# Intra-chunk score blocks of the recurrent layer: packed PSUM layout, smaller masks, batched masking and a two-buffer score tile

A Trainium2 kernel in Tile, reviewed for correctness before it was run.

## The reference

~~~python
import jax, jax.numpy as jnp
from jax import lax
import numpy as np
D_MODEL = 1024
BATCH = 1
SEQ = 1024
DEPTH = 2
DEC_BATCH = 1
DEC_SEQ = 32
PAST_LEN = 256
CHUNK = 64
N_A_LAYERS = DEPTH // 2
N_B_LAYERS = DEPTH - N_A_LAYERS
A_EXPAND = 128
A_HEADS = D_MODEL // A_EXPAND
A_DK = A_EXPAND
A_DV = D_MODEL // A_HEADS
B_HEAD_DIM = 64
B_Q_HEADS = D_MODEL // B_HEAD_DIM
B_KV_HEADS = 4
B_GROUP = B_Q_HEADS // B_KV_HEADS
WINDOW = 128
WIN_CHUNKS = WINDOW // CHUNK
D_FF = -(-8 * D_MODEL // (3 * 256)) * 256
ROPE_THETA = 10000.0
NORM_EPS = 1e-6
kernel_name = "hgrn2_yoco_swa_sink_stream_step"
F32 = jnp.float32
def rms_norm(x, w):
    xf = x.astype(F32)
    y = xf * lax.rsqrt(jnp.mean(xf * xf, axis=-1, keepdims=True) + NORM_EPS)
    return (y * w.astype(F32)).astype(x.dtype)
def rope(x, pos):
    half = x.shape[-1] // 2
    inv = ROPE_THETA ** (-jnp.arange(half, dtype=F32) / half)
    ang = pos.astype(F32)[:, None] * inv[None, :]
    cos = jnp.cos(ang)[:, None, :]
    sin = jnp.sin(ang)[:, None, :]
    xf = x.astype(F32)
    x1, x2 = xf[..., :half], xf[..., half:]
    return jnp.concatenate([x1 * cos - x2 * sin, x2 * cos + x1 * sin], axis=-1).astype(x.dtype)
def hgrn2_block(S, blk):
    q, k, v, lf = blk
    L = q.shape[1]
    b = jnp.cumsum(lf, axis=1)
    o_inter = jnp.einsum('blhk,bhkv->blhv', q * jnp.exp(b), S)
    causal = jnp.tril(jnp.ones((L, L), dtype=bool))
    e = b[:, :, None] - b[:, None, :]
    decay = jnp.exp(jnp.where(causal[None, :, :, None, None], e, -jnp.inf))
    scores = jnp.einsum('btshk,bshk->bhts', decay * q[:, :, None], k)
    o_intra = jnp.einsum('bhts,bshv->bthv', scores, v)
    b_last = b[:, -1]
    S_new = jnp.exp(b_last)[..., None] * S + jnp.einsum(
        'bshk,bshv->bhkv', k * jnp.exp(b_last[:, None] - b), v)
    return S_new, o_inter + o_intra
def hgrn2_scan(q, k, v, lf, S0, block_len):
    B, T = q.shape[:2]
    n = T // block_len
    def split(a):
        return a.reshape(B, n, block_len, *a.shape[2:]).swapaxes(0, 1)
    S, o = lax.scan(hgrn2_block, S0, (split(q), split(k), split(v), split(lf)))
    o = o.swapaxes(0, 1).reshape(B, T, A_HEADS, A_DV)
    return o, S
def hgrn2_mixer(h, w_in, lb, g_norm, w_out, S0, block_len):
    B, T, _ = h.shape
    q, f, i, g = jnp.split(h @ w_in, 4, axis=-1)
    lbf = lb.astype(F32)
    forget = lbf + (1.0 - lbf) * jax.nn.sigmoid(f.astype(F32))
    lf = jnp.log(forget)
    inp = 1.0 - forget
    shp = (B, T, A_HEADS, A_DK)
    o, S = hgrn2_scan(jax.nn.silu(q.astype(F32)).reshape(shp), inp.reshape(shp),
                      i.astype(F32).reshape(B, T, A_HEADS, A_DV), lf.reshape(shp),
                      S0.astype(F32), block_len)
    o = rms_norm(o, g_norm) * jax.nn.silu(g.astype(F32)).reshape(B, T, A_HEADS, A_DV)
    return o.reshape(B, T, D_MODEL).astype(h.dtype) @ w_out, S
def sink_attention(q, k, v, sinks, valid):
    s = jnp.einsum('bnqkgd,bnskd->bnkgqs', q.astype(F32), k.astype(F32)) * (B_HEAD_DIM ** -0.5)
    s = jnp.where(valid[None, :, None, None, None, :], s, -jnp.inf)
    sink = sinks.astype(F32).reshape(1, 1, B_KV_HEADS, B_GROUP, 1, 1)
    m = jnp.maximum(jnp.max(s, axis=-1, keepdims=True), sink)
    p = jnp.exp(s - m)
    denom = jnp.sum(p, axis=-1, keepdims=True) + jnp.exp(sink - m)
    return jnp.einsum('bnkgqs,bnskd->bnqkgd', p / denom, v.astype(F32))
def window_attention_prompt(q, k, v, sinks):
    B, T = q.shape[:2]
    n = T // CHUNK
    qb = q.reshape(B, n, CHUNK, B_KV_HEADS, B_GROUP, B_HEAD_DIM)
    def band(a):
        ap = jnp.pad(a, ((0, 0), (WIN_CHUNKS * CHUNK, 0), (0, 0), (0, 0)))
        ap = ap.reshape(B, n + WIN_CHUNKS, CHUNK, B_KV_HEADS, B_HEAD_DIM)
        return jnp.concatenate([ap[:, j:j + n] for j in range(WIN_CHUNKS + 1)], axis=2)
    key_pos = (jnp.arange(n)[:, None] - WIN_CHUNKS) * CHUNK + jnp.arange((WIN_CHUNKS + 1) * CHUNK)[None, :]
    o = sink_attention(qb, band(k), band(v), sinks, key_pos >= 0)
    return o.reshape(B, T, B_Q_HEADS * B_HEAD_DIM)
def window_attention_sample(q, k_all, v_all, sinks):
    B, T = q.shape[:2]
    Lk = k_all.shape[1]
    o = sink_attention(q.reshape(B, 1, T, B_KV_HEADS, B_GROUP, B_HEAD_DIM),
                       k_all[:, None], v_all[:, None], sinks, jnp.ones((1, Lk), dtype=bool))
    return o.reshape(B, T, B_Q_HEADS * B_HEAD_DIM)
def run_trunk(x, pos, hgrn_state, cache_k, cache_v, block_len,
              norm_mix_pre, norm_mix_post, norm_ffn_pre, norm_ffn_post, w_ffn_in, w_ffn_out,
              w_a_in, a_lower_bound, a_out_norm, w_a_out, kv_norm, w_kv, w_b_q, b_sinks, w_b_out):
    B, T, _ = x.shape
    lower = jnp.cumsum(jax.nn.softmax(a_lower_bound.astype(F32), axis=0), axis=0)
    new_states = []
    k_attn = v_attn = None
    for layer in range(DEPTH):
        h = rms_norm(x, norm_mix_pre[layer])
        if layer < N_A_LAYERS:
            mix, S = hgrn2_mixer(h, w_a_in[layer], lower[layer], a_out_norm[layer], w_a_out[layer],
                                 hgrn_state[layer], block_len)
            new_states.append(S.astype(x.dtype))
        else:
            if layer == N_A_LAYERS:
                k, v = jnp.split(rms_norm(x, kv_norm) @ w_kv, 2, axis=-1)
                k = rope(k.reshape(B, T, B_KV_HEADS, B_HEAD_DIM), pos)
                v = v.reshape(B, T, B_KV_HEADS, B_HEAD_DIM)
                if cache_k is None:
                    k_attn, v_attn = k, v
                else:
                    k_attn = jnp.concatenate([cache_k.astype(k.dtype), k], axis=1)
                    v_attn = jnp.concatenate([cache_v.astype(v.dtype), v], axis=1)
            j = layer - N_A_LAYERS
            q = rope((h @ w_b_q[j]).reshape(B, T, B_Q_HEADS, B_HEAD_DIM), pos)
            if cache_k is None:
                o = window_attention_prompt(q, k_attn, v_attn, b_sinks[j])
            else:
                o = window_attention_sample(q, k_attn, v_attn, b_sinks[j])
            mix = o.astype(x.dtype) @ w_b_out[j]
        x = x + rms_norm(mix, norm_mix_post[layer])
        hf = rms_norm(x, norm_ffn_pre[layer])
        a, b = jnp.split(hf @ w_ffn_in[layer], 2, axis=-1)
        x = x + rms_norm((jax.nn.silu(a) * b) @ w_ffn_out[layer], norm_ffn_post[layer])
    return x, jnp.stack(new_states), k_attn[:, -WINDOW:], v_attn[:, -WINDOW:]
def setup_inputs(seed: int = 0) -> dict:
    key = jax.random.key(seed)
    ks = jax.random.split(key, 24)
    nrm = jax.random.normal
    D = D_MODEL
    QW = B_Q_HEADS * B_HEAD_DIM
    KVW = B_KV_HEADS * B_HEAD_DIM
    return {
        "x_prompt": nrm(ks[0], (BATCH, SEQ, D), F32),
        "x_sample": nrm(ks[1], (DEC_BATCH, DEC_SEQ, D), F32),
        "state_hgrn": 0.5 * nrm(ks[2], (N_A_LAYERS, DEC_BATCH, A_HEADS, A_DK, A_DV), F32),
        "cache_k": nrm(ks[3], (DEC_BATCH, WINDOW, B_KV_HEADS, B_HEAD_DIM), F32),
        "cache_v": nrm(ks[4], (DEC_BATCH, WINDOW, B_KV_HEADS, B_HEAD_DIM), F32),
        "norm_mix_pre": 1.0 + 0.05 * nrm(ks[5], (DEPTH, D), F32),
        "norm_mix_post": 1.0 + 0.05 * nrm(ks[6], (DEPTH, D), F32),
        "norm_ffn_pre": 1.0 + 0.05 * nrm(ks[7], (DEPTH, D), F32),
        "norm_ffn_post": 1.0 + 0.05 * nrm(ks[8], (DEPTH, D), F32),
        "w_ffn_in": nrm(ks[9], (DEPTH, D, 2 * D_FF), F32) * D ** -0.5,
        "w_ffn_out": nrm(ks[10], (DEPTH, D_FF, D), F32) * D_FF ** -0.5,
        "w_a_in": nrm(ks[11], (N_A_LAYERS, D, 4 * D), F32) * D ** -0.5,
        "a_lower_bound": 0.1 * nrm(ks[12], (DEPTH, D), F32),
        "a_out_norm": 1.0 + 0.05 * nrm(ks[13], (N_A_LAYERS, A_HEADS, A_DV), F32),
        "w_a_out": nrm(ks[14], (N_A_LAYERS, D, D), F32) * D ** -0.5,
        "kv_norm": 1.0 + 0.05 * nrm(ks[15], (D,), F32),
        "w_kv": nrm(ks[16], (D, 2 * KVW), F32) * D ** -0.5,
        "w_b_q": nrm(ks[17], (N_B_LAYERS, D, QW), F32) * D ** -0.5,
        "b_sinks": 0.5 * nrm(ks[18], (N_B_LAYERS, B_Q_HEADS), F32),
        "w_b_out": nrm(ks[19], (N_B_LAYERS, QW, D), F32) * QW ** -0.5,
    }
def reference(x_prompt, x_sample, state_hgrn, cache_k, cache_v,
              norm_mix_pre, norm_mix_post, norm_ffn_pre, norm_ffn_post, w_ffn_in, w_ffn_out,
              w_a_in, a_lower_bound, a_out_norm, w_a_out, kv_norm, w_kv, w_b_q, b_sinks, w_b_out):
    weights = (norm_mix_pre, norm_mix_post, norm_ffn_pre, norm_ffn_post, w_ffn_in, w_ffn_out,
               w_a_in, a_lower_bound, a_out_norm, w_a_out, kv_norm, w_kv, w_b_q, b_sinks, w_b_out)
    Bp, Tp, _ = x_prompt.shape
    Ts = x_sample.shape[1]
    pos_prompt = jnp.arange(Tp)
    pos_sample = PAST_LEN + jnp.arange(Ts)
    zero_state = jnp.zeros((N_A_LAYERS, Bp, A_HEADS, A_DK, A_DV), x_prompt.dtype)
    y_prompt, st_p, k_p, v_p = run_trunk(x_prompt, pos_prompt, zero_state, None, None, CHUNK, *weights)
    y_sample, st_s, k_s, v_s = run_trunk(x_sample, pos_sample, state_hgrn, cache_k, cache_v, Ts, *weights)
    return (y_prompt, y_sample, st_p, st_s, k_p, v_p, k_s, v_s)
_drawn_inputs = setup_inputs
def setup_inputs(seed=0):
    import zlib
    import numpy as np
    out = dict(_drawn_inputs(seed))
    spreads = {}
    factors = {'b_sinks': 8.0}
    for name, (base, spread) in spreads.items():
        noise = np.random.default_rng([zlib.crc32(name.encode()), seed]).standard_normal(out[name].shape)
        drawn = base * np.exp(spread * noise) if base else spread * noise
        out[name] = __import__('jax').numpy.asarray(drawn.astype(out[name].dtype))
    for name, factor in factors.items():
        out[name] = (out[name] * factor).astype(out[name].dtype)
    return out
~~~

## The kernel before

This version passed the check below.

Parts that the change does not touch are left out, as marked.

~~~python
import numpy as np
from contextlib import ExitStack, nullcontext
import concourse.bass as bass
import concourse.bacc as bacc
import concourse.tile as tile
from concourse import bass_utils, mybir
F32 = mybir.dt.float32
F32R = mybir.dt.float32r
BF16 = mybir.dt.bfloat16
I32 = mybir.dt.int32
U8 = mybir.dt.uint8
AF = mybir.ActivationFunctionType
ALU = mybir.AluOpType
AX = mybir.AxisListType
PSUM = bass.MemoryType.PSUM
D = 1024
KT = 8
NP = 1024
NS = 32
NT = NP + NS
BL = [(0, 384), (384, 384), (768, 288)]
NB = 3
EPS = 1e-6
NF = 22
FBLK = [2, 4, 4, 4, 4, 4]
NEG = -1.0e38
PV = {n: 8 * i for i, n in enumerate(
    ["mix_pre0", "mix_post0", "ffn_pre0", "ffn_post0", "mix_pre1", "mix_post1", "ffn_pre1", "ffn_post1",
     "kv", "a_out", "lb0", "lb1"])}
def _masks():
    s = np.arange(128)[:, None]
    m = np.zeros((128, 704), np.float32)
    def level(group, unit, off, cols):
        w = 0
        for G in range(128 // group):
            for (b, delta) in cols:
                for i in range(unit):
                    t = G * group + b * unit + i
                    ok = (s // group == G) & ((s % group) // unit == b - delta)
                    m[:, off + w] = ok[:, 0]
                    w += 1
        return off + w
    o = level(4, 1, 0, [(0, 0), (1, 0), (2, 0), (3, 0), (1, 1), (2, 1), (3, 1), (2, 2), (3, 2), (3, 3)])
    rest = [(1, 1), (2, 1), (3, 1), (2, 2), (3, 2), (3, 3)]
    o = level(16, 4, o, rest)
    o = level(64, 16, o, rest)
    assert o == 704
    return m
def build(nc, tc, I, O):
    ctx = ExitStack()
    mult, add, sub, mn = ALU.mult, ALU.add, ALU.subtract, ALU.min
    cp = ctx.enter_context(tc.tile_pool(name="cp", bufs=1))
    xp = ctx.enter_context(tc.tile_pool(name="xp", bufs=1))
    tp = ctx.enter_context(tc.tile_pool(name="tp", bufs=1))
    pm = ctx.enter_context(tc.tile_pool(name="pm", bufs=4, space=PSUM))
    wp = ctx.enter_context(tc.tile_pool(name="wp", bufs=1))
    def pool(name, side="left"):
        p = tc.tile_pool(name=name, bufs=1, reuse_waits="tile", side=side)
        return p, p.__enter__()
    def close(p):
        p.__exit__(None, None, None)
    def tt(tag, bufs):
        return tp.tile([128, 384], F32, tag=tag, name=tag, bufs=bufs)
    def mmps():
        return pm.tile([128, 512], F32, tag="mm", name="mm")
    def tmp(bufs=4):
        return tp.tile([128, 384], F32, tag="tmp", name="tmp", bufs=bufs)
    def wunit(src, scale=None, pieces=1):
        st = wp.tile([128, 1024], F32, tag="wst", name="wst", bufs=2)
        cuts = [slice(i * 1024 // pieces, (i + 1) * 1024 // pieces) for i in range(pieces)]
        for s in cuts:
            nc.sync.dma_start(st[:, s], src[:, s])
        wh = wp.tile([128, 1024], F32R, tag="wh", name="wh", bufs=4)
        wl = wp.tile([128, 1024], F32R, tag="wl", name="wl", bufs=4)
        if scale is not None:
            name, k0 = scale
            for k in range(4):
                s = slice(k * 256, k * 256 + 256)
                nc.scalar.activation(wh[:, s], st[:, s], AF.Copy, scale=pcol(name, k0 + k))
                nc.vector.scalar_tensor_tensor(wl[:, s], st[:, s], pcol(name, k0 + k), wh[:, s].bitcast(F32), mult, sub)
        else:
            for s in cuts:
                nc.scalar.copy(wh[:, s], st[:, s])
                nc.vector.tensor_tensor(wl[:, s], st[:, s], wh[:, s].bitcast(F32), sub)
        return wh, wl
    def wpair(arr, i, scale=None):
        return [wunit(arr[2 * i + k], None if scale is None else (scale, 4 * k)) for k in range(2)]
    first_units = [wunit(I["wfq"][0], pieces=2)]
    ident = cp.tile([128, 128], F32, name="ident")
    pv = cp.tile([128, 96], F32, name="pv")
    nc.sync.dma_start(pv, I["pv"])
    ones = cp.tile([128, 128], F32, name="ones")
    nc.vector.memset(ones, 1.0)
    def pcol(name, k):
        c = PV[name] + k
        return pv[:, c:c + 1]
    last_mm = [None]
    def mm_fm(ps, W, units, col, ah, al, nk=4, width=256, k_off=0):
        n = len(units) * nk * 3
        i = 0
        for u, (wh, wl) in enumerate(units):
            for k in range(nk):
                c = k * width + col
                h, l = wh[:, c:c + 128], wl[:, c:c + 128]
                a, b = ah(k_off + u * nk + k), al(k_off + u * nk + k)
                for (w, x) in ((h, a), (h, b), (l, a)):
                    last_mm[0] = nc.tensor.matmul(ps[:, :W], w, x, start=i == 0, stop=i == n - 1)
                    i += 1
    def mm_tm(ps, rows, units, xh, xl, t0):
        n = 24
        i = 0
        for u, (wh, wl) in enumerate(units):
            for k in range(4):
                h, l = wh[:, k * 256:k * 256 + 256], wl[:, k * 256:k * 256 + 256]
                kt = u * 4 + k
                a, b = xh[:, kt, t0:t0 + rows], xl[:, kt, t0:t0 + rows]
                for (x, w) in ((a, h), (b, h), (a, l)):
                    last_mm[0] = nc.tensor.matmul(ps[:rows, :256], x, w, start=i == 0, stop=i == n - 1)
                    i += 1
    def after_dense():
        return nullcontext() if last_mm[0] is None else tc.issue_after(last_mm[0].ins)
    def newton(dst, ss, n, cnt, wtag):
        v = tp.tile([128, n], F32, tag=wtag + "v", name="nv", bufs=2)
        t = tp.tile([128, n], F32, tag=wtag + "t", name="nt", bufs=2)
# ... lines 125 to 131 left out
    def newacc(b):
        acc = tt("acc", 3)
        if BL[b][1] < 384:
            nc.gpsimd.memset(acc[:, BL[b][1]:], 1.0)
        return acc
    def sq_acc(acc, W, src, first):
        if first:
            nc.scalar.activation(acc[:, :W], src, AF.Square)
        else:
            q = tmp()
            nc.scalar.activation(q[:, :W], src, AF.Square)
            nc.gpsimd.tensor_tensor(acc[:, :W], acc[:, :W], q[:, :W], add)
    def rstd(acc, r, ps=None):
        ps = mmps() if ps is None else ps
        with after_dense():
            for j in range(3):
                nc.tensor.matmul(ps[:, j:j + 1], acc[:, j * 128:(j + 1) * 128], ones[:, 0:1], start=True, stop=True)
        newton(r, ps[:, 0:3], 3, D, "n3")
    def rbcast(dst, r, W, ps=None):
        dm = tt("dm", 1).rearrange("p (a b) -> p a b", a=3)
        nc.vector.tensor_tensor(dm, ident.unsqueeze(1).broadcast_to([128, 3, 128]),
                                r.unsqueeze(2).broadcast_to([128, 3, 128]), mult)
        ps = mmps() if ps is None else ps
        with after_dense():
            nc.tensor.matmul(ps[:, :W], ones, dm.rearrange("p a b -> p (a b)")[:, :W], start=True, stop=True)
        nc.scalar.copy(dst[:, :W], ps[:, :W])
    def newx(b):
        W = BL[b][1]
        xh = xp.tile([128, KT, W], F32R, tag=f"xh{b}", name=f"xh{b}")
        xl = xp.tile([128, KT, W], F32R, tag=f"xl{b}", name=f"xl{b}")
        return xh, xl
    def put_x(b, k, src, xs, wname):
        W = BL[b][1]
        xh, xl = xs
        if wname is None:
            nc.scalar.copy(xh[:, k, :], src)
            nc.vector.tensor_tensor(xl[:, k, :], src, xh[:, k, :].bitcast(F32), sub)
        else:
            nc.scalar.activation(xh[:, k, :], src, AF.Copy, scale=pcol(wname, k))
            nc.vector.scalar_tensor_tensor(xl[:, k, :], src, pcol(wname, k), xh[:, k, :].bitcast(F32), mult, sub)
    def postnorm(b, mix, acc, w2, xold, wnext, spill, yout, done, more=None, fine=False):
        W = BL[b][1]
        xos = []
        def load():
            k = len(xos)
            if k < KT:
                xo = tt("xo", 2) if more is None or k % 5 < 2 else more()
                nc.sync.dma_start(xo[:, :W], xold[:, k, :])
                xos.append(xo)
        for _ in range(2 if more is None else 5):
            load()
        r2 = tp.tile([128, 3], F32, tag="r2", name="r2", bufs=2)
# ... lines 184 to 204 left out
        if yout is None:
            done(xs, None, None)
            yield
            r = cp.tile([128, 3], F32, tag=f"rt{b}", name=f"rt{b}")
            rstd(nacc, r)
            yield
            rb = cp.tile([128, W], F32, tag=f"rb{b}", name=f"rb{b}")
            rbcast(rb, r, W)
            done(xs, r, rb)
    def ffn(L, nx, post, wmix, w2, xold, wnext, spill, yout, res):
# ... lines 215 to 217 left out
        def fin_half(j, b, half):
            if j not in wu:
                wu[j] = wpair(I[f"wfi{L}"], j)
            if j not in gs:
                gs[j] = (gp.tile([128, NT], F32R, tag="gh", name="gh", bufs=5),
                         gp.tile([128, NT], F32R, tag="gl", name="gl", bufs=5))
            W = BL[b][1]
# ... lines 225 to 227 left out
            return ps
        def fin_ev(j, b, pa, pb):
            c0, W = BL[b]
            rb = nx[b][2]
# ... lines 232 to 258 left out
        mix = mp.tile([128, KT, NT], F32, tag="mix", name="mix")
        last = len(FBLK) - 1
        accs, ts = {}, {}
        def fout(fi, blocks):
            f = FBLK[fi]
            w = 1024 // f
            base = sum(FBLK[:fi])
            for u in range(f):
                unit = wunit(I[f"wfo{L}"][base + u])
                for m in range(w // 128):
                    k = u * (w // 128) + m
                    for b in blocks:
                        c0, W = BL[b]
                        ps = mmps()
                        mm_fm(ps, W, [unit], m * 128, lambda q: gs[base + q][0][:, c0:c0 + W],
                              lambda q: gs[base + q][1][:, c0:c0 + W], nk=f, width=w)
                        dst = mix[:, k, c0:c0 + W]
                        if fi == 0:
                            nc.scalar.copy(dst, ps[:, :W])
                        else:
                            nc.vector.tensor_tensor(dst, dst, ps[:, :W], add)
                        if fi == last:
                            if k == 0:
                                accs[b] = newacc(b)
                            sq_acc(accs[b], W, dst, k == 0)
                if fi == last and blocks[0] > 0:
                    for _ in range(steps[4 + u]):
                        step(blocks[0] - 1)
        def step(b):
            if b not in ts:
# ... lines 289 to 291 left out
                ts[b] = postnorm(b, mix[:, :, c0:c0 + W], accs[b], w2, xold[b], wnext,
                                 None if spill is None else spill[b], None if yout is None else yout[b], done,
                                 lambda: mp.tile([128, 384], F32, tag="xo", name="xo", bufs=3))
            next(ts[b], None)
# ... lines 296 to 325 left out
        step(2)
    xs0d = [tc.dram_tile([128, KT, W], F32, name=f"xsa{b}") for b, (_, W) in enumerate(BL)]
    xs1d = [tc.dram_tile([128, KT, W], F32, name=f"xsb{b}") for b, (_, W) in enumerate(BL)]
    xs2d = [tc.dram_tile([128, KT, W], F32, name=f"xsc{b}") for b, (_, W) in enumerate(BL)]
    xin = [I[f"x{b}"] for b in range(NB)]
    V, KE = nc.vector, nc.gpsimd
    xs, rts, rbs = [None] * NB, [None] * NB, [None] * NB
    lb = cp.tile([128, 8], F32, name="lb")
    oml = cp.tile([128, 8], F32, name="oml")
    l0, l1 = pv[:, PV["lb0"]:PV["lb0"] + 8], pv[:, PV["lb1"]:PV["lb1"] + 8]
    mx = cp.tile([128, 8], F32, name="mx")
    e0 = cp.tile([128, 8], F32, name="e0")
    e1 = cp.tile([128, 8], F32, name="e1")
# ... lines 339 to 351 left out
    def outproj(b, arr, pre, w2, xold, wnext, spill, fine=False):
        W = BL[b][1]
        oh, ol = os[b]
        mix = mbs[b].tile([128, KT, 384], F32, tag="mixb", name="mixb", bufs=1)
        acc = newacc(b)
        for k in range(KT):
# ... lines 358 to 360 left out
            mm_fm(ps, W, units, (k % 2) * 128, lambda q: oh[:, q, :], lambda q: ol[:, q, :])
            nc.scalar.copy(mix[:, k, :W], ps[:, :W])
            sq_acc(acc, W, mix[:, k, :W], k == 0)
            yield
# ... lines 365 to 370 left out
    with tc.tile_pool(name="hp", bufs=1) as hp, \
            tc.tile_pool(name="hps", bufs=1, space=PSUM) as hps:
        def ht(tag, bufs=2):
            return hp.tile([128, 384], F32, tag=tag, name=tag, bufs=bufs)
        def xload(b, mid=None):
            W = BL[b][1]
            xs[b] = newx(b)
            acc = newacc(b)
            if b < 2:
                xa = mb.tile([128, KT, 384], F32, tag="mixb", name="mixb", bufs=1)
            for k in range(KT):
                if k == 4 and mid is not None:
                    mid()
                if b < 2:
                    xo = xa[:, k, :]
                    if k % 2 == 0:
                        nc.sync.dma_start(xa[:, k:k + 2, :W], xin[b][:, k:k + 2, :])
                else:
                    xo = tt("xo", 2)
                    nc.sync.dma_start(xo[:, :W], xin[b][:, k, :])
                put_x(b, k, xo[:, :W], xs[b], "mix_pre0")
                sq_acc(acc, W, xo[:, :W], k == 0)
            yield
            r = rts[b] = cp.tile([128, 3], F32, tag=f"rt{b}", name=f"rt{b}")
            rstd(acc, r, hps.tile([128, 512], F32, tag="po", name="po", bufs=1) if b == 0 else None)
            yield
            rb = rbs[b] = cp.tile([128, W], F32, tag=f"rb{b}", name=f"rb{b}")
            rbcast(rb, r, W, hps.tile([128, 512], F32, tag="hs", name="hs", bufs=1) if b == 0 else None)
        xl0 = xload(0, lambda: first_units.append(wunit(I["wfq"][1])))
        next(xl0)
        nc.sync.dma_start(ident, I["ident"])
        msk = hp.tile([128, 704], U8, name="msk")
        for c in (0, 352):
            mf = tmp()
            nc.sync.dma_start(mf[:, :352], I["msk"][:, c:c + 352])
            nc.vector.tensor_copy(msk[:, c:c + 352], mf[:, :352])
        NAT = 6
        atp = [hp.tile([128, 128], F32, name=f"atp{i}") for i in range(NAT)]
        ats = hp.tile([32, 32], F32, name="ats")
        for t in atp + [ats]:
            nc.gpsimd.memset(t, 0.0)
        at_i = [0]
        vts, o_raw, ssq, r_o = {}, {}, {}, {}
        state = [hp.tile([128, 128], F32, name=f"state{h}") for h in range(8)]
        def vproj(p, b):
            units = wpair(I["wi"], p)
            W = BL[b][1]
            vt = vts[p, b] = hp.tile([128, 3, 256], F32, tag="vt", name="vt", bufs=2)
            for jl in range(3):
                rows = min(128, W - jl * 128)
                ps = mmps()
                mm_tm(ps, rows, units, xs[b][0], xs[b][1], jl * 128)
# ... lines 423 to 425 left out
        def gproj(p, b):
            units = wpair(I["wg"], p)
            W = BL[b][1]
            ro = hp.tile([128, 6], F32, tag="ro", name="ro", bufs=2)
            newton(ro, ssq[p, b], 6, 128, "n6")
            for jl in range(3):
# ... lines 432 to 434 left out
                sg = hp.tile([128, 256], F32, tag="sg", name="sg", bufs=2)
# ... lines 436 to 442 left out
        def stage_a(c, h, b):
            W = BL[b][1]
            Wp = 384 if W == 384 else 320
            units = first_units if h == b == 0 else wpair(I["wfq"], h)
            xh, xl = xs[b]
            c.update(h=h, b=b, W=W, Wp=Wp)
            c["F"] = Ft = ht("F", 1)
            c["K"] = Kt = ht("K")
            c["XX"] = XX = hp.tile([128, 96, 10], F32, tag="XX", name="XX", bufs=2)
            if Wp > W:
                nc.gpsimd.memset(Ft[:, W:Wp], 1.0)
                nc.gpsimd.memset(XX[:, W // 4:Wp // 4, 0:4], 0.0)
            pf = mmps()
            mm_fm(pf, W, units, 0, lambda k: xh[:, k, :], lambda k: xl[:, k, :])
# ... lines 457 to 463 left out
            rb = rbs[b]
            t = tmp()
            V.tensor_tensor(t[:, :W], pf[:, :W], rb[:, :W], mult)
            nc.scalar.activation(t[:, :W], t[:, :W], AF.Sigmoid)
            V.tensor_scalar(Ft[:, :W], t[:, :W], oml[:, h:h + 1], lb[:, h:h + 1], mult, add)
            nc.scalar.activation(Kt[:, :Wp], Ft[:, :Wp], AF.Copy, bias=1.0, scale=-1.0)
            t = tmp()
            t2 = tmp()
            V.tensor_tensor(t[:, :W], pq_[:, :W], rb[:, :W], mult)
            nc.scalar.activation(t2[:, :W], t[:, :W], AF.Sigmoid)
            V.tensor_tensor(XX[:, :W // 4, 0:4], t[:, :W].rearrange("p (g i) -> p g i", i=4),
                            t2[:, :W].rearrange("p (g i) -> p g i", i=4), mult)
        def stage_b(c):
            Wp = c["Wp"]
            Ft, Kt, XX = c["F"], c["K"], c["XX"]
            W4, W16, G = Wp // 4, Wp // 16, Wp // 64
            c["YY"] = YY = hp.tile([128, 24, 28], F32, tag="YY", name="YY", bufs=1)
            c["ZZ"] = ZZ = hp.tile([128, 6, 112], F32, tag="ZZ", name="ZZ", bufs=1)
            c["K4"], c["K16"], c["K64"], c["Q64"] = K4, K16, K64, Q64 = ht("K4"), ht("K16", 1), ht("K64"), ht("Q64")
            SF = hp.tile([128, 96, 2], F32, tag="SF", name="SF", bufs=1)
            D4 = hp.tile([128, 96], F32, tag="D4", name="D4", bufs=1)
            D16 = hp.tile([128, 24], F32, tag="D16", name="D16", bufs=1)
            c["D64"] = D64 = hp.tile([128, 6], F32, tag="D64", name="D64", bufs=2)
# ... lines 487 to 490 left out
            X = XX[:, :W4]
# ... lines 492 to 494 left out
            Y = YY[:, :W16]
            Xv = X.rearrange("p (a b) x -> p a b x", b=4)
            Fw = Ft[:, :Wp].rearrange("p (a b i) -> p a b i", b=4, i=4)
            for i, ix in enumerate((0, 4, 7, 9)):
                V.tensor_tensor(Y[:, :, i:16:4], Xv[:, :, :, ix], Fw[:, :, :, 0], mult)
            suffix(Fv, W4)
            Kv = Kt[:, :Wp].rearrange("p (g i) -> p g i", i=4)
            K4v = K4[:, :Wp].rearrange("p (g i) -> p g i", i=4)
            nc.scalar.copy(K4v[:, :, 3], Kv[:, :, 3])
            KE.tensor_tensor(K4v[:, :, 2], Kv[:, :, 2], Fv[:, :, 3], mult)
            KE.tensor_tensor(D4[:, :W4], Fv[:, :, 0], SF[:, :W4, 0], mult)
            KE.tensor_tensor(K4v[:, :, 0:2], Kv[:, :, 0:2], SF[:, :W4], mult)
            def level(n, u, Dt, src, q_out, k_in, k_out, D_out):
                Dv = Dt.rearrange("p (g i) -> p g i", i=4)
                V.tensor_tensor(src[:, :, 4 * u:6 * u].rearrange("p a (b i) -> p a b i", i=u),
                                src[:, :, 2 * u:4 * u].rearrange("p a (b i) -> p a b i", i=u),
                                Dv[:, :, 1:3].unsqueeze(3).broadcast_to([128, n, 2, u]), mult)
                o, s = q_out(0, src[:, :, 0:u])
                nc.scalar.copy(o, s)
                for bb, off in ((1, u), (2, 4 * u)):
                    o, s = q_out(bb, src[:, :, off:off + u])
                    d = q_out(bb, Dv[:, :, 0:1].broadcast_to([128, n, u]))[1]
                    V.tensor_tensor(o, s, d, mult)
                V.tensor_tensor(src[:, :, 6 * u:7 * u], src[:, :, 5 * u:6 * u],
                                Dv[:, :, 1:2].broadcast_to([128, n, u]), mult)
                o, s = q_out(3, src[:, :, 6 * u:7 * u])
                V.tensor_tensor(o, s, q_out(3, Dv[:, :, 0:1].broadcast_to([128, n, u]))[1], mult)
                suffix(Dv, n)
                ki = k_in.rearrange("p (a b i) -> p a b i", b=4, i=u)
                ko = k_out.rearrange("p (a b i) -> p a b i", b=4, i=u)
                KE.tensor_tensor(D_out, Dv[:, :, 0], SF[:, :n, 0], mult)
                nc.scalar.copy(ko[:, :, 3], ki[:, :, 3])
                KE.tensor_tensor(ko[:, :, 2], ki[:, :, 2], Dv[:, :, 3:4].broadcast_to([128, n, u]), mult)
                KE.tensor_tensor(ko[:, :, 0:2], ki[:, :, 0:2],
                                 SF[:, :n].unsqueeze(3).broadcast_to([128, n, 2, u]), mult)
            Z = ZZ[:, :G]
            Zq = Z[:, :, 0:64].rearrange("p g (c b i) -> p g c b i", c=4, b=4)
            level(W16, 4, D4[:, :W4], Y,
                  lambda bb, s: (Zq[:, :, :, bb, :], s.rearrange("p (g c) i -> p g c i", c=4)),
                  K4[:, :Wp], K16[:, :Wp], D16[:, :W16])
            Qv = Q64[:, :Wp].rearrange("p (g c i) -> p g c i", c=4, i=16)
            level(G, 16, D16[:, :W16], Z, lambda bb, s: (Qv[:, :, bb, :], s),
                  K16[:, :Wp], K64[:, :Wp], D64[:, :G])
        def masked(at, rows, n4, n16, n64, p1, p2, p3):
            a = at.rearrange("p (g i) -> p g i", i=4)
            m = msk[:rows, 0:n4 * 10].rearrange("p (g x) -> p g x", x=10)
            d = p1.rearrange("p (g x) -> p g x", x=10)
            for (o0, x0, x1) in ((0, 0, 4), (1, 4, 7), (2, 7, 9), (3, 9, 10)):
                V.copy_predicated(a[:, :, o0:4], m[:, :, x0:x1], d[:, :, x0:x1])
            a = at.rearrange("p (g i) -> p g i", i=16)
            m = msk[:rows, 320:320 + n16 * 24].rearrange("p (g x) -> p g x", x=24)
            d = p2.rearrange("p (g x) -> p g x", x=24)
            for (o0, x0, x1) in ((4, 0, 12), (8, 12, 20), (12, 20, 24)):
                V.copy_predicated(a[:, :, o0:16], m[:, :, x0:x1], d[:, :, x0:x1])
            if n64 == 0:
                V.copy_predicated(at[:, 16:32], msk[:rows, 512:528], p3)
                return
            a = at.rearrange("p (g i) -> p g i", i=64)
            m = msk[:rows, 512:512 + n64 * 96].rearrange("p (g x) -> p g x", x=96)
            d = p3.rearrange("p (g x) -> p g x", x=96)
            for (o0, x0, x1) in ((16, 0, 48), (32, 48, 80), (48, 80, 96)):
                V.copy_predicated(a[:, :, o0:64], m[:, :, x0:x1], d[:, :, x0:x1])
        def stage_c(c):
            b = c["b"]
            Kt, XX, YY, ZZ, K4, K16, K64, Q64 = (c[n] for n in ("K", "XX", "YY", "ZZ", "K4", "K16", "K64", "Q64"))
            c["n"] = n = 3 if b < 2 else 2
            c["AT"] = []
            for q in range(n):
                pa = hps.tile([128, 512], F32, tag="hsc", name="psA", bufs=2)
                pb = hps.tile([128, 512], F32, tag="hsc", name="psB", bufs=2)
                cs = slice(q * 128, q * 128 + 128)
                nc.tensor.matmul(pa[:, 0:320], Kt[:, cs], XX[:, 32 * q:32 * q + 32, :].rearrange("p a b -> p (a b)"),
                                 start=True, stop=True)
                nc.tensor.matmul(pa[:, 320:512], K4[:, cs], YY[:, 8 * q:8 * q + 8, 4:28], start=True, stop=True)
                nc.tensor.matmul(pb[:, 0:192], K16[:, cs], ZZ[:, 2 * q:2 * q + 2, 16:112], start=True, stop=True)
                nc.tensor.matmul(pb[0:64, 192:256], K64[:, q * 128:q * 128 + 64],
                                 Q64[:, q * 128 + 64:q * 128 + 128], start=True, stop=True)
                at = atp[at_i[0] % NAT]
                at_i[0] += 1
                masked(at, 128, 32, 8, 2, pa[:, 0:320], pa[:, 320:512], pb[:, 0:192])
                nc.scalar.copy(at[0:64, 64:128], pb[0:64, 192:256])
                c["AT"].append(at)
            if b == 2:
                pa = hps.tile([128, 512], F32, tag="hsc", name="psA", bufs=2)
                nc.tensor.matmul(pa[:32, 0:80], Kt[:, 256:288], XX[:, 64:72, :].rearrange("p a b -> p (a b)"),
                                 start=True, stop=True)
                nc.tensor.matmul(pa[:32, 320:368], K4[:, 256:288], YY[:, 16:18, 4:28], start=True, stop=True)
                nc.tensor.matmul(pa[:32, 400:416], K16[:, 256:288], ZZ[:, 4, 16:32], start=True, stop=True)
                masked(ats, 32, 8, 2, 0, pa[:32, 0:80], pa[:32, 320:368], pa[:32, 400:416])
            c["D128"] = D128 = hp.tile([128, 3], F32, tag="D128", name="D128", bufs=2)
            Qh = Q64[:, :n * 128].rearrange("p (c t i) -> p c t i", t=2, i=64)
            Kh = K64[:, :n * 128].rearrange("p (c t i) -> p c t i", t=2, i=64)
            Dh = c["D64"][:, :2 * n].rearrange("p (c t) -> p c t", t=2)
            V.tensor_tensor(Qh[:, :, 1], Qh[:, :, 1], Dh[:, :, 0:1].broadcast_to([128, n, 64]), mult)
            KE.tensor_tensor(Kh[:, :, 0], Kh[:, :, 0], Dh[:, :, 1:2].broadcast_to([128, n, 64]), mult)
            KE.tensor_tensor(D128[:, :n], Dh[:, :, 0], Dh[:, :, 1], mult)
        def stage_d(c):
            h, b, n = c["h"], c["b"], c["n"]
            hc = (h % 2) * 128
            vt = vts[h // 2, b]
            Q64, K64 = c["Q64"], c["K64"]
            oraw = o_raw[h, b] = hp.tile([128, 3, 128], F32, tag="oraw", name="oraw", bufs=9)
            if h % 2 == 0:
                ssq[h // 2, b] = hp.tile([128, 6], F32, tag="ssq", name="ssq", bufs=2)
                if b == 2:
                    nc.gpsimd.memset(ssq[h // 2, b], 1.0)
            sso = ssq[h // 2, b][:, 3 * (h % 2):3 * (h % 2) + 3]
            chunks = [(q, 128, at, c["D128"][:, q:q + 1]) for q, at in enumerate(c["AT"])]
            if b == 2:
                chunks.append((2, 32, ats, c["D64"][:, 4:5]))
                S0 = hp.tile([128, 128], F32, tag="S", name="S", bufs=1)
                nc.sync.dma_start(S0, I["state"][h])
            pt = hps.tile([128, 512], F32, tag="hs", name="pt", bufs=1)
            kT = hp.tile([128, 3, 128], F32, tag="kT", name="kT", bufs=1)
            po = hps.tile([128, 512], F32, tag="po", name="po", bufs=1)
            for (q, rows, _, _) in chunks:
                nc.tensor.transpose(pt[:rows, q * 128:q * 128 + 128], K64[:, q * 128:q * 128 + rows], ident)
            kTf = kT.rearrange("p a b -> p (a b)")
            nc.scalar.copy(kTf[:, :n * 128], pt[:, :n * 128])
            if b == 2:
                nc.scalar.copy(kTf[:32, 256:384], pt[:32, 256:384])
            for (q, rows, at, _) in chunks:
                nc.tensor.matmul(po[:rows, q * 128:q * 128 + 128], at[:rows, :rows], vt[:rows, q, hc:hc + 128],
                                 start=q == 0, stop=False, skip_group_check=True)
            yield
            pu = hps.tile([128, 512], F32, tag="hs", name="pu", bufs=1)
            for (q, rows, _, _) in chunks:
                nc.tensor.matmul(pu[:, q * 128:q * 128 + 128], kT[:rows, q], vt[:rows, q, hc:hc + 128],
                                 start=True, stop=True)
            for (q, rows, _, dcol) in chunks:
                j = 3 * b + q
                S = S0 if j == 8 else state[h]
                pq = pu[:, q * 128:q * 128 + 128]
                if j == 0:
                    nc.scalar.copy(S, pq)
                    continue
                nc.tensor.matmul(po[:rows, q * 128:q * 128 + 128], Q64[:, q * 128:q * 128 + rows], S, start=False,
                                 stop=True, skip_group_check=True)
                V.scalar_tensor_tensor(S, S, dcol, pq, mult, add)
                if j == 7:
                    nc.sync.dma_start(O["st_p"][h], S)
                if j == 8:
                    nc.sync.dma_start(O["st_s"][h], S)
                if q < 2:
                    yield
            of = oraw.rearrange("p a b -> p (a b)")
            nc.scalar.copy(of[:, :n * 128], po[:, :n * 128])
            if b == 2:
                nc.scalar.copy(of[:32, 256:384], po[:32, 256:384])
            for (q, rows, _, _) in chunks:
                jk = hp.tile([128, 128], F32, tag="jk", name="jk", bufs=1)
                nc.scalar.activation(jk[:rows], oraw[:rows, q, :], AF.Square, accum_out=sso[:rows, q:q + 1])
        def oback(b):
            W = BL[b][1]
            oh, ol = os[b] = newx(b)
            for h in range(8):
                pt = hps.tile([128, 512], F32, tag="hsc", name="pgt", bufs=2)
                for jl in range(3):
                    rows = min(128, W - jl * 128)
                    nc.tensor.transpose(pt[:, jl * 128:jl * 128 + rows], o_raw[h, b][:rows, jl, :],
                                        ident[:rows, :rows])
                nc.scalar.copy(oh[:, h, :], pt[:, :W])
                V.tensor_tensor(ol[:, h, :], pt[:, :W], oh[:, h, :].bitcast(F32), sub)
        def op0(b):
            return outproj(b, I["wao"], "a_out", "mix_post0", xin, "ffn_pre0", xs0d)
        OP = [op0(b) for b in range(NB)]
        p1 = p2 = None
        xld = None
        for b in range(NB):
            fill = {h: [] for h in range(8)}
            for p in range(4):
                fill[2 * p].append(lambda p=p, b=b: go(v0 if p == b == 0 else vproj(p, b), 4))
                if p < 3:
                    fill[2 * p + 3].append(lambda p=p, b=b: gproj(p, b))
            if b > 0:
                fill[1].append(lambda b=b: (gproj(3, b - 1), oback(b - 1)))
                o = OP[b - 1]
                for h in (2, 3, 4):
                    fill[h].append(lambda o=o: go(o, 2))
                if b == 1:
                    fill[6].append(lambda o=o: go(o, 2))
            if b == 2:
                for h, n in ((0, 1), (1, 2), (4, 1), (5, 1)):
                    fill[h].insert(0, lambda n=n: go(OP[0], n))
            for h in range(8):
                c = {}
                ga = stage_a(c, h, b)
                gd = stage_d(p2) if p2 is not None else iter(())
                go(ga)
                go(gd)
                go(ga)
                go(gd, 2)
                if p1 is not None:
                    stage_c(p1)
                go(gd, 2)
                for f in fill[h]:
                    f()
                stage_b(c)
                p2, p1 = p1, c
                if xld is not None:
                    go(xld)
                if b + 1 < NB and h == 3:
                    xld = xload(b + 1)
                    go(xld)
        gd = stage_d(p2)
        go(gd)
        go(OP[1])
        go(gd, 4)
        stage_c(p1)
        gd = stage_d(p1)
        go(gd, 5)
        gproj(3, 2)
# ... lines 707 to 710 left out
    for i in range(8):
        go(post)
        if i in (0, 1, 5, 7):
            go(OP[1], 2 if i == 1 else 1)
    def run(g):
        for _ in g or ():
# ... lines 717 to 725 left out
    def split_v(vf, rows, vt):
        vv = vf[:rows].rearrange("p (g d) -> p g d", g=4)
        nc.scalar.copy(vt[:rows, :, 0:64], vv)
        nc.vector.tensor_tensor(vt[:rows, :, 64:128], vv, vt[:rows, :, 0:64].bitcast(F32), sub)
        return vt
    def rope(b, units, res):
        W = BL[b][1]
# ... lines 733 to 738 left out
        if cosin[b] is None:
            yield
            c0 = BL[b][0]
            cosin[b] = [ap.tile([128, 384], F32, tag=t, name=t, bufs=1) for t in ("cosr", "sinr")]
# ... lines 743 to 746 left out
        a = ap.tile([128, 2, 384], F32, tag="ra", name="ra", bufs=1)
# ... lines 748 to 755 left out
    def kproj(b):
# ... lines 757 to 763 left out
        kb = kbs[b] = ap.tile([128, 4, 512], F32, tag="kb", name="kb", bufs=2)
# ... lines 765 to 772 left out
    def vproj1(b):
        W = BL[b][1]
        xh, xl = xs[b]
        units = wpair(I["wv"], 0, scale="kv")
        for jl in range(3):
# ... lines 778 to 788 left out
            vts[j] = split_v(vf, rows, ap.tile([128, 4, 128], F32R, tag="vt", name="vt", bufs=6))
# ... lines 790 to 804 left out
    with tc.tile_pool(name="aps", bufs=1, space=PSUM, reuse_waits="tile") as aps:
        nsink = ap2.tile([128, 16], F32, name="nsink")
# ... lines 807 to 810 left out
        mk = ap2.tile([128, 384], BF16, name="mk")
        nc.vector.tensor_copy(mk, mkf)
        kc = ap2.tile([128, 4, 128], F32, name="kc")
# ... lines 814 to 816 left out
        vc = split_v(vcf, 128, ap2.tile([128, 4, 128], F32R, name="vc"))
# ... lines 818 to 820 left out
        def qproj(b, g):
            W = BL[b][1]
# ... lines 823 to 828 left out
            qt = ap2.tile([128, 2, W], F32, tag="qt", name="qt", bufs=4)
            nc.sync.dma_start(qt, qd.rearrange("pi pr hf r t -> (pr hf r) pi t"))
            qts[b, g] = qt
        def att_s(b, g, jl):
# ... lines 833 to 845 left out
            rm = ap2.tile([128, 4], F32, tag="rm", name="rm", bufs=2)
            pss = []
            for pr in range(2):
                ps = aps.tile([128, 512], F32, tag="sc", name="sc", bufs=2)
# ... lines 850 to 866 left out
            ng = ap2.tile([128, 4], F32, tag="ng", name="ng", bufs=2)
            es = ap2.tile([128, 4], F32, tag="es", name="es", bufs=2)
            rs = ap2.tile([128, 4], F32, tag="rs", name="rs", bufs=2)
# ... lines 870 to 872 left out
            P = ap2.tile([128, 4, 256], F32, tag="P", name="P", bufs=2)
# ... lines 874 to 882 left out
        def att_t(c):
            rows, P = c["rows"], c["P"]
            N = 4 * rows
            off = c["lo"]
            c["pt"] = []
            for (vt, n) in c["vals"]:
                ptp = aps.tile([128, 512], F32, tag="pt", name="ptp", bufs=2)
# ... lines 890 to 893 left out
                pth = ap2.tile([128, 512], F32R, tag="pth", name="pth", bufs=2)
                ptl = ap2.tile([128, 512], F32R, tag="ptl", name="ptl", bufs=2)
# ... lines 896 to 898 left out
        def att_v(c):
            rows, g, qs, vals = c["rows"], c["g"], c["qs"], c["vals"]
            N = 4 * rows
            oh, ol = os[c["b"]]
            pav = aps.tile([128, 512], F32, tag="pt", name="pav", bufs=2)
# ... lines 904 to 929 left out
        OP = [op1(b) for b in range(NB)]
# ... lines 931 to 980 left out
def pack(inp):
# ... lines 982 to 984 left out
    A = {f"x{b}": np.ascontiguousarray(xt[:, :, c0:c0 + W]) for b, (c0, W) in enumerate(BL)}
# ... lines 986 to 1027 left out
    A["cos"] = np.ascontiguousarray(np.tile(np.cos(ang).astype(np.float32), (4, 1)))
    A["sin"] = np.ascontiguousarray(np.tile(np.sin(ang).astype(np.float32), (4, 1)))
    return A
OUTS = {**{f"y{b}": (128, KT, W) for b, (_, W) in enumerate(BL)},
# ... lines 1032 to 1040 left out
def kernel(**inputs):
    A = pack(inputs)
    nc = bacc.Bacc("TRN2", target_bir_lowering=False, num_devices=1)
    I = {k: nc.dram_tensor("in_" + k, v.shape, mybir.dt.from_np(v.dtype), kind="ExternalInput").ap()
         for k, v in A.items()}
    O = {k: nc.dram_tensor("out_" + k, s, F32, kind="ExternalOutput").ap() for k, s in OUTS.items()}
# ... lines 1047 to 1051 left out
~~~

## The change

The hierarchical intra-chunk scores are computed only where they can be non-zero: 32-row blocks for the 4- and 16-level products and 64-row halves for the 64-level. Each block writes its own PSUM partitions, so all chunks of a head fit in two banks. The mask shrinks from 704 to 224 columns and is broadcast over the chunks, so each predicated copy serves up to three chunks. A compact `at32` tile collects the two inner levels, and ScalarE copies its blocks onto the diagonal of a `[128, 3, 128]` score tile, of which two rotate.

~~~diff
--- before.py
+++ after.py
@@ -28,24 +28,23 @@
     ["mix_pre0", "mix_post0", "ffn_pre0", "ffn_post0", "mix_pre1", "mix_post1", "ffn_pre1", "ffn_post1",
      "kv", "a_out", "lb0", "lb1"])}
 def _masks():
     s = np.arange(128)[:, None]
-    m = np.zeros((128, 704), np.float32)
-    def level(group, unit, off, cols):
+    m = np.zeros((128, 224), np.float32)
+    def level(block, group, unit, off, cols):
         w = 0
-        for G in range(128 // group):
+        for G in range(block // group):
             for (b, delta) in cols:
                 for i in range(unit):
-                    t = G * group + b * unit + i
-                    ok = (s // group == G) & ((s % group) // unit == b - delta)
+                    ok = ((s % block) // group == G) & ((s % group) // unit == b - delta)
                     m[:, off + w] = ok[:, 0]
                     w += 1
         return off + w
-    o = level(4, 1, 0, [(0, 0), (1, 0), (2, 0), (3, 0), (1, 1), (2, 1), (3, 1), (2, 2), (3, 2), (3, 3)])
+    o = level(32, 4, 1, 0, [(0, 0), (1, 0), (2, 0), (3, 0), (1, 1), (2, 1), (3, 1), (2, 2), (3, 2), (3, 3)])
     rest = [(1, 1), (2, 1), (3, 1), (2, 2), (3, 2), (3, 3)]
-    o = level(16, 4, o, rest)
-    o = level(64, 16, o, rest)
-    assert o == 704
+    o = level(32, 16, 4, o, rest)
+    o = level(64, 64, 16, o, rest)
+    assert o == 224
     return m
 def build(nc, tc, I, O):
     ctx = ExitStack()
     mult, add, sub, mn = ALU.mult, ALU.add, ALU.subtract, ALU.min
@@ -398,17 +397,16 @@
             rbcast(rb, r, W, hps.tile([128, 512], F32, tag="hs", name="hs", bufs=1) if b == 0 else None)
         xl0 = xload(0, lambda: first_units.append(wunit(I["wfq"][1])))
         next(xl0)
         nc.sync.dma_start(ident, I["ident"])
-        msk = hp.tile([128, 704], U8, name="msk")
-        for c in (0, 352):
-            mf = tmp()
-            nc.sync.dma_start(mf[:, :352], I["msk"][:, c:c + 352])
-            nc.vector.tensor_copy(msk[:, c:c + 352], mf[:, :352])
-        NAT = 6
-        atp = [hp.tile([128, 128], F32, name=f"atp{i}") for i in range(NAT)]
-        ats = hp.tile([32, 32], F32, name="ats")
-        for t in atp + [ats]:
+        msk = hp.tile([128, 224], U8, name="msk")
+        mf = tmp()
+        nc.sync.dma_start(mf[:, :224], I["msk"])
+        nc.vector.tensor_copy(msk, mf[:, :224])
+        NAT = 2
+        ats = [hp.tile([128, 3, 128], F32, name=f"at{i}") for i in range(NAT)]
+        at32s = [hp.tile([128, 3, 32], F32, name=f"at32_{i}") for i in range(NAT)]
+        for t in ats + at32s:
             nc.gpsimd.memset(t, 0.0)
         at_i = [0]
         vts, o_raw, ssq, r_o = {}, {}, {}, {}
         state = [hp.tile([128, 128], F32, name=f"state{h}") for h in range(8)]
@@ -534,54 +532,69 @@
                   K4[:, :Wp], K16[:, :Wp], D16[:, :W16])
             Qv = Q64[:, :Wp].rearrange("p (g c i) -> p g c i", c=4, i=16)
             level(G, 16, D16[:, :W16], Z, lambda bb, s: (Qv[:, :, bb, :], s),
                   K16[:, :Wp], K64[:, :Wp], D64[:, :G])
-        def masked(at, rows, n4, n16, n64, p1, p2, p3):
-            a = at.rearrange("p (g i) -> p g i", i=4)
-            m = msk[:rows, 0:n4 * 10].rearrange("p (g x) -> p g x", x=10)
-            d = p1.rearrange("p (g x) -> p g x", x=10)
+        def masked(at, at32, pa, pb, rows, q0, n):
+            qs = slice(q0, q0 + n)
+            def mask(off, g, x, x0, x1):
+                m = msk[:rows, off:off + g * x].rearrange("p (g x) -> p g x", x=x)[:, :, x0:x1]
+                return m.unsqueeze(1).broadcast_to([rows, n, g, x1 - x0])
+            a = at32[:rows, qs].rearrange("p q (g i) -> p q g i", i=4)
+            d = pa[:rows, qs, 0:80].rearrange("p q (g x) -> p q g x", x=10)
             for (o0, x0, x1) in ((0, 0, 4), (1, 4, 7), (2, 7, 9), (3, 9, 10)):
-                V.copy_predicated(a[:, :, o0:4], m[:, :, x0:x1], d[:, :, x0:x1])
-            a = at.rearrange("p (g i) -> p g i", i=16)
-            m = msk[:rows, 320:320 + n16 * 24].rearrange("p (g x) -> p g x", x=24)
-            d = p2.rearrange("p (g x) -> p g x", x=24)
+                V.copy_predicated(a[:, :, :, o0:4], mask(0, 8, 10, x0, x1), d[:, :, :, x0:x1])
+            a = at32[:rows, qs].rearrange("p q (g i) -> p q g i", i=16)
+            d = pa[:rows, qs, 80:128].rearrange("p q (g x) -> p q g x", x=24)
             for (o0, x0, x1) in ((4, 0, 12), (8, 12, 20), (12, 20, 24)):
-                V.copy_predicated(a[:, :, o0:16], m[:, :, x0:x1], d[:, :, x0:x1])
-            if n64 == 0:
-                V.copy_predicated(at[:, 16:32], msk[:rows, 512:528], p3)
+                V.copy_predicated(a[:, :, :, o0:16], mask(80, 2, 24, x0, x1), d[:, :, :, x0:x1])
+            for j in range(0, rows, 32):
+                nc.scalar.copy(at[j:j + 32, qs, j:j + 32], at32[j:j + 32, qs])
+            if rows == 32:
+                V.copy_predicated(at[:32, q0, 16:32], msk[:32, 128:144], pb[:32, q0, 0:16])
                 return
-            a = at.rearrange("p (g i) -> p g i", i=64)
-            m = msk[:rows, 512:512 + n64 * 96].rearrange("p (g x) -> p g x", x=96)
-            d = p3.rearrange("p (g x) -> p g x", x=96)
-            for (o0, x0, x1) in ((16, 0, 48), (32, 48, 80), (48, 80, 96)):
-                V.copy_predicated(a[:, :, o0:64], m[:, :, x0:x1], d[:, :, x0:x1])
+            for h0 in (0, 64):
+                hs = slice(h0, h0 + 64)
+                for (o0, x0, x1) in ((16, 0, 48), (32, 48, 80), (48, 80, 96)):
+                    V.copy_predicated(at[hs, qs, h0 + o0:h0 + 64],
+                                      msk[hs, 128 + x0:128 + x1].unsqueeze(1).broadcast_to([64, n, x1 - x0]),
+                                      pb[hs, qs, x0:x1])
+            nc.scalar.copy(at[0:64, qs, 64:128], pb[0:64, qs, 96:160])
         def stage_c(c):
             b = c["b"]
             Kt, XX, YY, ZZ, K4, K16, K64, Q64 = (c[n] for n in ("K", "XX", "YY", "ZZ", "K4", "K16", "K64", "Q64"))
             c["n"] = n = 3 if b < 2 else 2
-            c["AT"] = []
+            c["AT"] = at = ats[at_i[0] % NAT]
+            at32 = at32s[at_i[0] % NAT]
+            at_i[0] += 1
+            pa = hps.tile([128, 512], F32, tag="hsc", name="psA", bufs=2)[:, :384].rearrange("p (q x) -> p q x", q=3)
+            pb = hps.tile([128, 512], F32, tag="hsc", name="psB", bufs=2)[:, :480].rearrange("p (q x) -> p q x", q=3)
+            blocks = [(q, j) for q in range(n) for j in range(4)] + ([(2, 0)] if b == 2 else [])
+            for (q, j) in blocks:
+                rs = slice(32 * j, 32 * j + 32)
+                cs = slice(q * 128 + 32 * j, q * 128 + 32 * j + 32)
+                g = 32 * q + 8 * j
+                nc.tensor.matmul(pa[rs, q, 0:80], Kt[:, cs], XX[:, g:g + 8, :].rearrange("p a b -> p (a b)"),
+                                 start=True, stop=True, skip_group_check=True)
+            for (q, j) in blocks:
+                rs = slice(32 * j, 32 * j + 32)
+                cs = slice(q * 128 + 32 * j, q * 128 + 32 * j + 32)
+                g = 8 * q + 2 * j
+                nc.tensor.matmul(pa[rs, q, 80:128].rearrange("p (a b) -> p a b", a=2), K4[:, cs], YY[:, g:g + 2, 4:28],
+                                 start=True, stop=True, skip_group_check=True)
+            if b == 2:
+                nc.tensor.matmul(pb[:32, 2, 0:16], K16[:, 256:288], ZZ[:, 4, 16:32], start=True, stop=True,
+                                 skip_group_check=True)
             for q in range(n):
-                pa = hps.tile([128, 512], F32, tag="hsc", name="psA", bufs=2)
-                pb = hps.tile([128, 512], F32, tag="hsc", name="psB", bufs=2)
-                cs = slice(q * 128, q * 128 + 128)
-                nc.tensor.matmul(pa[:, 0:320], Kt[:, cs], XX[:, 32 * q:32 * q + 32, :].rearrange("p a b -> p (a b)"),
-                                 start=True, stop=True)
-                nc.tensor.matmul(pa[:, 320:512], K4[:, cs], YY[:, 8 * q:8 * q + 8, 4:28], start=True, stop=True)
-                nc.tensor.matmul(pb[:, 0:192], K16[:, cs], ZZ[:, 2 * q:2 * q + 2, 16:112], start=True, stop=True)
-                nc.tensor.matmul(pb[0:64, 192:256], K64[:, q * 128:q * 128 + 64],
-                                 Q64[:, q * 128 + 64:q * 128 + 128], start=True, stop=True)
-                at = atp[at_i[0] % NAT]
-                at_i[0] += 1
-                masked(at, 128, 32, 8, 2, pa[:, 0:320], pa[:, 320:512], pb[:, 0:192])
-                nc.scalar.copy(at[0:64, 64:128], pb[0:64, 192:256])
-                c["AT"].append(at)
+                for h in range(2):
+                    hs = slice(64 * h, 64 * h + 64)
+                    nc.tensor.matmul(pb[hs, q, 0:96], K16[:, q * 128 + 64 * h:q * 128 + 64 * h + 64],
+                                     ZZ[:, 2 * q + h, 16:112], start=True, stop=True, skip_group_check=True)
+            for q in range(n):
+                nc.tensor.matmul(pb[0:64, q, 96:160], K64[:, q * 128:q * 128 + 64],
+                                 Q64[:, q * 128 + 64:q * 128 + 128], start=True, stop=True, skip_group_check=True)
+            masked(at, at32, pa, pb, 128, 0, n)
             if b == 2:
-                pa = hps.tile([128, 512], F32, tag="hsc", name="psA", bufs=2)
-                nc.tensor.matmul(pa[:32, 0:80], Kt[:, 256:288], XX[:, 64:72, :].rearrange("p a b -> p (a b)"),
-                                 start=True, stop=True)
-                nc.tensor.matmul(pa[:32, 320:368], K4[:, 256:288], YY[:, 16:18, 4:28], start=True, stop=True)
-                nc.tensor.matmul(pa[:32, 400:416], K16[:, 256:288], ZZ[:, 4, 16:32], start=True, stop=True)
-                masked(ats, 32, 8, 2, 0, pa[:32, 0:80], pa[:32, 320:368], pa[:32, 400:416])
+                masked(at, at32, pa, pb, 32, 2, 1)
             c["D128"] = D128 = hp.tile([128, 3], F32, tag="D128", name="D128", bufs=2)
             Qh = Q64[:, :n * 128].rearrange("p (c t i) -> p c t i", t=2, i=64)
             Kh = K64[:, :n * 128].rearrange("p (c t i) -> p c t i", t=2, i=64)
             Dh = c["D64"][:, :2 * n].rearrange("p (c t) -> p c t", t=2)
@@ -598,11 +611,11 @@
                 ssq[h // 2, b] = hp.tile([128, 6], F32, tag="ssq", name="ssq", bufs=2)
                 if b == 2:
                     nc.gpsimd.memset(ssq[h // 2, b], 1.0)
             sso = ssq[h // 2, b][:, 3 * (h % 2):3 * (h % 2) + 3]
-            chunks = [(q, 128, at, c["D128"][:, q:q + 1]) for q, at in enumerate(c["AT"])]
+            chunks = [(q, 128, c["AT"][:, q, :], c["D128"][:, q:q + 1]) for q in range(n)]
             if b == 2:
-                chunks.append((2, 32, ats, c["D64"][:, 4:5]))
+                chunks.append((2, 32, c["AT"][:, 2, :], c["D64"][:, 4:5]))
                 S0 = hp.tile([128, 128], F32, tag="S", name="S", bufs=1)
                 nc.sync.dma_start(S0, I["state"][h])
             pt = hps.tile([128, 512], F32, tag="hs", name="pt", bufs=1)
             kT = hp.tile([128, 3, 128], F32, tag="kT", name="kT", bufs=1)
~~~

## The check

The check is the build for the chip, then a run in the instruction-level simulator with its race detector on. The run must end, and the outputs must be finite and agree with the reference within bounds. The ways it can end:

A. it passes
B. a data race: two accesses to the same memory (SBUF, PSUM or DRAM) that nothing orders, a PSUM bank conflict among them
C. a semaphore race: a wait that different increments can meet, or an increment or clear that is not ordered with a wait and can change what the wait sees
D. deadlock or hang: instructions wait on each other for ever, whether the build finds the cycle, the simulator stops, or the run times out
E. NaN or inf turns up in an output or on the way
F. wrong values: finite, but they differ from the reference by more than the check allows
G. a read of memory that was never written or still holds another tile's data, or an access out of bounds
H. the build refuses the kernel: no space, an operand or instruction that the hardware rules do not allow, or a check of the builder such as low-precision accumulation
I. the chip stops the program with an error

## The review, before the run

**Mask layout.** The widths are 8 groups × 10 = 80, then 2 × 24 = 48, then 1 × 96, which total 224 and satisfy `assert o == 224`. The offsets in `mask(0, 8, 10, ...)`, `mask(80, 2, 24, ...)` and `msk[hs, 128 + x0:128 + x1]` match. Taking `s % block` repeats the pattern for every 32-row block and 64-row half.

**Operand indices.** Block (q, j) starts at token 128q + 32j. That is 4-group 32q + 8j, 16-group 8q + 2j and, for halves, 64-group 2q + h. These are the slices of `XX`, `YY` and `ZZ` used. For b = 2 the tail uses `XX` groups 64:72, `YY` 16:18 and `ZZ[:, 4, 16:32]`, as before.

**Score coverage.** `at32` takes the pairs inside each 16-group. The four ScalarE copies place it on the 32×32 diagonal blocks, and the 64-level copies follow. A diagonal copy wipes that level's earlier values inside the block, such as s 0–15 against t 16–31, and the later predicated copy rewrites them. Between the two 32-blocks of a half, target units 2 and 3 against source units 0 and 1 are covered by (2,1), (2,2), (3,2) and (3,3). The cross-half block is overwritten whole. Everything else stays zero from the memsets, because no use writes outside the positions that a full 128-row use writes. For the tail only `[:32, :32]` of chunk 2 is used, and it is refreshed.

**PSUM layout and initialisation.** `pa` uses 3 × 128 = 384 columns and `pb` 3 × 160 = 480, each within one bank. For q < n all four quadrants of `pa` and both halves of `pb` are written before `masked`. At b = 2, chunk 2 is read only on rows 0:32, where it was written. Every matmul has start and stop set. Per the Trainium skill's "PSUM — Partial Sum Buffer", a start clears written-bits but leaves data, and nothing here accumulates. The earlier version also started several groups in one bank.

**Slots and ordering.** `hsc` has two slots, and `pa` is first written before `pb`. All their matmuls precede their readers, so no slot waits on later work. The total is still eight banks. Each `stage_c` advances `at_i` once, so head i rewrites the score tile of head i−2. That tile's reader, the `po` matmul before the first yield of `stage_d`, was emitted one iteration earlier. Tile orders this WAR, the DVE→ACT handoff of `at32`, the ACT→DVE writes of `at`, and the ACT and DVE reads of `pb`.

**Vector operands.** The largest predicated copies have three free dimensions, as do existing `tensor_tensor` calls such as those on `Zq`. Only the data is in PSUM and the mask is the sole SBUF input, so there is no two-PSUM or mixed-quadrant read. Starts at 32, 64 and 96 fit their 32- or 64-partition extents.

**SBUF.** Masks plus score tiles were 704 + 3072 + 128 = 3904 bytes per partition and are now 224 + 3072 + 768 = 4064. That is 160 bytes more, in a pool whose remaining room is not visible.

**Least trusted place.** `nc.tensor.matmul(pa[rs, q, 0:80], Kt[:, cs], ...)` puts fp32 output at partitions 32, 64 and 96 with no explicit tile position. No visible earlier matmul writes at a non-zero partition. "TensorE: Matmul & The Clock Gate" in the Trainium skill allows output starts of 0/32/64/96, with the column tile following the output. M = 32 never crosses a quadrant, and the M = 64 writes start at 0 or 64. The operands are plain F32, not the float32r that forces the full column group. All use the full 128 rows, so there is no row-tile collision. A stricter builder rule about start 96 is the main remaining doubt.

**Numerics.** The same products are formed over the same 128-deep contraction and merely fewer are computed, so values should not move.

Chances: A 0.70, B 0.04, C 0.01, D 0.03, E 0.01, F 0.05, G 0.03, H 0.12, I 0.01.

Forecast: A

## The result

The version passed the check. It also gave the right result on a Trainium2 chip.

## Why

The version passed the simulator check and gave the right result on the chip. No run with a part left out is shown, so the reasons below come from the code. Every slip named is not run.

**Output partitions.** The new matmuls write at starts 0, 32, 64 and 96: `nc.tensor.matmul(pa[rs, q, 0:80], Kt[:, cs], ...)`. With M = 32 each output fills one quadrant, and the `pb` halves have M = 64 at start 0 or 64. The Trainium skill's page "TensorE: Matmul & The Clock Gate" takes the column tile from the output's start partition and lists those four starts. The passing build and the chip run agree. A 32-row block starting off a multiple of 32 would leave that rule.

**Several starts in one bank and quadrant.** Within one quadrant of `pa`, the 80-column and 48-column products of each chunk each use `start=True`. The skill's page "PSUM — Partial Sum Buffer" says a start clears the written-bits of the bank over the quadrants written, but not the data. Each matmul covers its whole 128-deep contraction with `start=True, stop=True` into its own columns, so nothing depends on a bit surviving. Splitting a contraction into two interleaved matmuls would break this: a neighbour's start would turn the second half's add into an overwrite.

**What is read is written.** For b < 2, n = 3 and `blocks` has 12 entries, so all four quadrants of all three chunks of `pa` are filled. In `pb` the first 96 columns of each chunk are written on both halves and the last 64 on rows 0 to 63, the rows that are read. For b = 2, n = 2: eight blocks plus `(2, 0)`. The 128-row call then reads only chunks 0 and 1. The 32-row call reads `pa[:32, 2]` and `pb[:32, 2, 0:16]`, both written. Passing n = 3 to the first call at b = 2 would read rows 32 to 127 of chunk 2, which nothing wrote.

**Order inside the score tile.** `nc.scalar.copy(at[j:j + 32, qs, j:j + 32], at32[j:j + 32, qs])` copies whole 32 × 32 blocks. It places zeros where rows 0–15 meet columns 16–31. The later 64-level copy, starting at `o0` = 16, puts the real scores there. The tail does the same with `at[:32, q0, 16:32]`. Issuing the 64-level copies first would let the block copy erase those scores, giving finite wrong values.

**Stale values.** Predicated copies leave masked-off positions alone, so the zeros from the memsets must last. They do, because no use writes outside the positions that a full 128-row use writes. In the tail, chunk 2 may hold full 128-row scores from an earlier block, but `at[:rows, :rows]` reads only a 32 × 32 corner that has been copied afresh.

**Two score tiles.** In the head loop, the first `go(gd)` comes before `stage_c(p1)`. The `po` matmuls that read `c["AT"]` precede the first yield of `stage_d`. Head i's `stage_c` reuses the tile of head i − 2, whose `po` matmuls were traced in the previous trip. Tile's tracking orders the other engine pairs too, among them DVE to ACT through `at32`, then ACT to DVE on `at`.

**PSUM slots.** `hsc` has two slots. `pa` and `pb` are first written in that order, and all their matmuls precede their readers, so neither waits on later work: the earlier tiles in those slots have had all their uses traced by then. The pools still total 4 + 2 + 1 + 1 = 8 banks.

The evidence does not settle how much SBUF room was left, the body of `go`, or whether the change saves time.

## On a chip

Here the chip run is shown and gave the right result, so the starts at partitions 32, 64 and 96 hold on silicon for this kernel. The check counts a PSUM bank conflict as a data race, so the simulator pass speaks to that too. On a chip, the skill's PSUM page says a bank collision ends with status 1004 and can give wrong data, and that one group's start clearing another's written-bits gives wrong numbers without any error. How often this kernel was run on the chip is not shown.

## The review in hindsight

The forecast of A was right. A step that held was working through the score coverage: "A diagonal copy wipes that level's earlier values inside the block, such as s 0–15 against t 16–31, and the later predicated copy rewrites them." That closed one route to wrong values.

The step on initialisation, "At b = 2, chunk 2 is read only on rows 0:32, where it was written", closed the unwritten-PSUM suspicion.

The place given least trust, fp32 outputs at start 96, was argued from the skill page and from M fitting its quadrant. The passing build and chip run bore that out, so the 0.12 kept on H was caution about builder rules that could not be seen.

The SBUF count of 160 more bytes is correct as raw bytes and was rightly left as unproved room.

## What to carry to other kernels

When score blocks are packed into PSUM by partition quadrant, list the (chunk, quadrant) pairs written and compare them with the slices each reader takes, the short tail included. Check that each output's start and height fit whole quadrants, with M = 32 at start 0, 32, 64 or 96 and M = 64 at start 0 or 64 as here, and that several starts sharing a bank and quadrant each finish their sum before the next start, as they do here with one matmul each. Where one step copies whole blocks and another does masked writes, find the positions both touch and confirm that the write whose values must stand comes later; here that is the masked write. A masked write also relies on untouched positions staying zero, so check that every reuse of the tile writes the same positions or that the reader avoids the rest.
